# A change to a kernel

A Trainium2 kernel in raw Bass. Each change is traced through the code before it is run; then its result is given, and at the end why.

## The inputs

From the reference program:

~~~python
D_MODEL = 2048
BATCH = 1
SEQ = 256
DEPTH = 1
HEAD_DIM = 128
LRU_BLOCKS = 6
LRU_BD = 128
LRU_W = LRU_BLOCKS * LRU_BD
LRU_C = 8.0
CONV_W = 4
SWA_HEADS = 6
SWA_W = SWA_HEADS * HEAD_DIM
DILATED_PATTERNS = ((128, 1), (512, 4), (2048, 16))
SB_HEADS = 4
SB_W = SB_HEADS * HEAD_DIM
MIX_W = LRU_W + SWA_W + SB_W
IN_W = 2 * LRU_W + 3 * SWA_W + 3 * SB_W
Q_BLOCK = 128
REL_BUCKETS = 32
REL_MAX_DIST = 2048
PEER_HEADS = 8
PEER_NKEYS = 128
PEER_EXPERTS = PEER_NKEYS * PEER_NKEYS
PEER_DQ = 256
PEER_TOPK = 16
TOK_BLOCK = 128
NEG_INF = -1e30
EPS = 1e-6
kernel_name = "hybrid_lru_dilated_stickbreak_peer_block"
_drawn_inputs = setup_inputs
def setup_inputs(seed: int = 0) -> dict:
    key = jax.random.key(seed)
    ks = jax.random.split(key, 24)
    D = D_MODEL
    f32 = jnp.float32
    def nrm(k, shape, s):
        return jax.random.normal(k, shape, f32) * s
    u = jax.random.uniform(ks[13], (DEPTH, LRU_W), f32, minval=0.9, maxval=0.999)
    sig = u ** (1.0 / LRU_C)
    lam = jnp.log(sig) - jnp.log1p(-sig)
    return {
        "x": nrm(ks[0], (BATCH, SEQ, D), 1.0),
        "c": nrm(ks[1], (BATCH, D), 1.0),
        "w_mod": nrm(ks[2], (DEPTH, D, 6 * D), 0.5 * D ** -0.5),
        "b_mod": nrm(ks[3], (DEPTH, 6 * D), 0.02),
        "norm_mix": 1.0 + nrm(ks[4], (DEPTH, D), 0.02),
        "norm_ffn": 1.0 + nrm(ks[5], (DEPTH, D), 0.02),
        "w_in": nrm(ks[6], (DEPTH, D, IN_W), D ** -0.5),
        "conv_w": nrm(ks[7], (DEPTH, CONV_W, LRU_W), CONV_W ** -0.5),
        "conv_b": nrm(ks[8], (DEPTH, LRU_W), 0.02),
        "lru_w_rec": nrm(ks[9], (DEPTH, LRU_BLOCKS, LRU_BD, LRU_BD), LRU_BD ** -0.5),
        "lru_b_rec": nrm(ks[10], (DEPTH, LRU_W), 0.02),
        "lru_w_in": nrm(ks[11], (DEPTH, LRU_BLOCKS, LRU_BD, LRU_BD), LRU_BD ** -0.5),
        "lru_b_in": nrm(ks[12], (DEPTH, LRU_W), 0.02),
        "lru_lambda": lam,
        "rel_bias": nrm(ks[14], (REL_BUCKETS, SWA_HEADS), 0.1),
        "gnorm_lru": 1.0 + nrm(ks[15], (DEPTH, LRU_W), 0.02),
        "gnorm_swa": 1.0 + nrm(ks[16], (DEPTH, SWA_W), 0.02),
        "gnorm_sb": 1.0 + nrm(ks[17], (DEPTH, SB_W), 0.02),
        "w_out": nrm(ks[18], (DEPTH, MIX_W, D), MIX_W ** -0.5),
        "peer_wq": nrm(ks[19], (DEPTH, D, PEER_HEADS * PEER_DQ), D ** -0.5),
        "peer_subkeys": nrm(ks[20], (DEPTH, PEER_HEADS, 2, PEER_NKEYS, PEER_DQ // 2), (PEER_DQ // 2) ** -0.5),
        "peer_u": nrm(ks[21], (DEPTH, PEER_EXPERTS, D), D ** -0.5),
        "peer_v": nrm(ks[22], (DEPTH, PEER_EXPERTS, D), 1.0),
        "final_norm": 1.0 + nrm(ks[23], (D,), 0.02),
    }
def setup_inputs(seed=0):
    import zlib
    import numpy as np
    out = dict(_drawn_inputs(seed))
    spreads = {}
    factors = {'norm_mix': 3.73,
     'conv_b': 2.819,
     'lru_b_rec': 31.574,
     'lru_b_in': 24.613,
     'rel_bias': 3.337,
     'gnorm_lru': 96.27,
     'gnorm_swa': 99.625,
     'gnorm_sb': 124.255,
     'final_norm': 23.201,
     'norm_ffn': 18.718}
    for name, (base, spread) in spreads.items():
        noise = np.random.default_rng([zlib.crc32(name.encode()), seed]).standard_normal(out[name].shape)
        drawn = base * np.exp(spread * noise) if base else spread * noise
        out[name] = jnp.asarray(drawn.astype(out[name].dtype))
    for name, factor in factors.items():
        out[name] = (out[name] * factor).astype(out[name].dtype)
    return out
~~~

## The kernel

This version passes the check below. Parts that the changes do not touch are left out, as marked.

~~~python
from contextlib import ExitStack
import concourse.bass as bass
import numpy as np
from concourse import mybir
P = 128
F32 = mybir.dt.float32
F32R = mybir.dt.float32r
I32 = mybir.dt.int32
U32 = mybir.dt.uint32
ALU = mybir.AluOpType
ACT = mybir.ActivationFunctionType
AX = mybir.AxisListType
T = 256
TT = T // P
D = 2048
KD = D // P
EPS = 1e-6
LRU_N, SWA_H, SB_H = 6, 6, 4
CONV_W = 4
LRU_C = 8.0
HEAD_SCALE = 128.0 ** -0.5
PATTERNS = ((128, 1), (512, 4), (2048, 16))
BUCKETS, MAX_DIST = 32, 2048
NEG_INF = -1e30
TAKEN = -3.0e38
PEER_H, TOPK = 8, 16
HC = 2 * PEER_H
NB = 128
XA, QC, KC, VC, QB, KB, VB, GA, NZ = 0, 6, 10, 14, 18, 24, 30, 36, 42
N_OUT = NZ
N_WQ = N_OUT + KD
N_U = N_WQ + KD
W_RING = 4
N_SLAB = KD
M_G1 = 2 * KD
M_S2 = M_G1 + KD
M_C2 = M_S2 + KD
M_G2 = M_C2 + KD
M_ALL = M_G2 + KD
M_RING0 = 6
M_RING = 4
M_MID = 36
GB = 2
FIRST = 12
EARLY = 20
LAG = 24
NV = NB // GB
assert LAG % (4 * GB) == 0
TAILS = LAG // GB // 4
V_TAIL = NV - 4 * TAILS + 2
GT = 4
TQ = 4
TW = T // TQ
SPREADS = T // GT
HOT_RING = 4
PAR = {}
_at = 0
for _name, _n in (("c", KD), ("norm_mix", KD), ("norm_ffn", KD), ("final_norm", KD), ("b_mod", 6 * KD),
                  ("conv_w", CONV_W * LRU_N), ("conv_b", LRU_N), ("b_rec", LRU_N), ("b_in", LRU_N),
                  ("lam", LRU_N), ("gnorm", LRU_N + SWA_H + SB_H)):
    PAR[_name] = (_at, _n)
    _at += _n
N_PAR = _at
CST = {"ident": (0, P), "iota": (P, P)}
N_CST = 2 * P
MIX = {"after": (0, P), "strict": (P, T), "bar": (P + T, T), "times": (P + 2 * T, T)}
N_MIX = P + 3 * T
N_SHIFT = T + P
class Steps:
    def __init__(self, engine, sem):
        self.engine, self.sem, self.n = engine, sem, 0
    def did(self, ins):
        ins.then_inc(self.sem, 1)
        self.n += 1
        return self.n
    def settle(self, n=None):
        self.engine.wait_ge(self.sem, self.n if n is None else n)
def hybrid_block(nc, xT, par, cst, mixc, shifts, relb, wmod, wst, lruw, subk, vtab, rel_dram, gates_dram, res_dram, out):
    ctx = ExitStack()
    with ctx:
        def sem(name):
            return ctx.enter_context(nc.semaphore(name))
        base = (nc.sbuf_base + 31) // 32 * 32
        size = (nc.sbuf_usable_end - base) // 4 - 8
        ctx.enter_context(nc.sbuf_tensor("slab", [P, size], F32))
        def at(name, kb, shape, dt=F32):
            assert kb * 256 + int(np.prod(shape)) <= size, name
            return nc.alloc_sbuf_tensor_at(name, [P, *shape], dt, offset=base + int(kb * 1024))
# ... lines 89 to 97 left out
        wraw = at("wraw", 13.5, [W_RING, KD, P])
        wlo = at("wlo", 13.5, [W_RING, KD, P], F32R)
        hid = at("hid", 45.5, [KD, T])
        h_lo = at("h_lo", 45.5, [KD, T], F32R)
# ... lines 102 to 114 left out
        th = at("th", 115.5, [LRU_N, T])
        vs = at("vs", 121.5, [TT, SWA_H + SB_H, P])
        relbias = at("relbias", 131.5, [SWA_H, T])
        mix_sb = at("mix_sb", 145.5, [N_MIX])
        csil_row = at("csil_row", 149.5, [D])
        mod_ring = [at(f"mod_ring{i}", 157.5 + 8 * i, [D]) for i in range(M_RING)]
        lw = at("lw", 213.5, [2, LRU_N, P])
        zs0, zs1 = at("zs0", 205.5, [SB_H, T]), at("zs1", 209.5, [SB_H, P])
        e0, e1 = at("e0", 137.5, [SB_H, T]), at("e1", 211.5, [SB_H, P])
        sp0, sp1 = at("sp0", 141.5, [SB_H, T]), at("sp1", 189.5, [SB_H, P])
        yc = at("yc", 61.5 + QC, [SB_H, T])
        l1 = at("l1", 97.5, [SWA_H, T])
        l0 = at("l0", 109.5, [SWA_H, P])
        pt0 = at("pt0", 61.5 + QB, [SWA_H, T])
        pt1 = at("pt1", 61.5 + KB, [SWA_H, P])
        squares1 = at("squares1", 97.5, [KD, T])
        sq_ring = at("sq_ring", 61.5, [4, T])
        res = at("res", 189.5, [KD, T])
        h_hi = at("h_hi", 61.5, [KD, T], F32R)
        chi = at("chi", 173.5, [4, KD, P], F32R)
        qry = at("qry", 213.5, [4, T])
        eqs = at("eqs", 205.5, [PEER_H, T])
        k = 77.5
        score = at("score", k, [TT, HC, P]); k += 16
        left = at("left", k, [TT, HC, P]); k += 16
        cand = at("cand", k, [PEER_H, T]); k += 8
        cleft = at("cleft", k, [PEER_H, T]); k += 8
        subk_sb = at("subk_sb", k, [HC, P]); k += 8
        top_v = at("top_v", k, [TT, HC, TOPK]); k += 2
        top_i = at("top_i", k, [TT, HC, TOPK], U32); k += 2
        top_f = at("top_f", k, [TT, HC, TOPK]); k += 2
        best_i = at("best_i", k, [PEER_H, TOPK], I32); k += 0.5
        half_i = at("half_i", k, [PEER_H, TOPK], I32); k += 0.5
        half_f = at("half_f", k, [PEER_H, TOPK]); k += 0.5
        pick_t = at("pick_t", k, [TT, 3, PEER_H, TOPK]); k += 3
        assert k <= 157.5
        gstage = at("gstage", 85.5, [2, NB, TW])
        hot_a = at("hot_a", 173.5, [HOT_RING, GT, P])
        hot_b = at("hot_b", 181.5, [HOT_RING, GT, P])
        whi = at("whi", 77.5, [W_RING, KD, P], F32R)
        vraw = at("vraw", 109.5, [2 * GB, D])
        vlo = at("vlo", 109.5, [2 * GB, D], F32R)
        vhi = [at("vhi01", 141.5, [2, D], F32R)[:, j] for j in range(2)]
        vhi += [at("vhi23", 157.5, [2, D], F32R)[:, j] for j in range(2)]
        yacc = at("yacc", 173.5, [D])
        gring = at("gring", 181.5, [2, TQ, GB, TW])
        praw = at("praw", 185.5, [2, GB, T])
        plo = at("plo", 185.5, [2, GB, T], F32R)
        phi = at("phi", 189.5, [2, GB, T], F32R)
        act_u = at("act_u", 193.5, [LAG, T])
        y0 = at("y0", 141.5, [D])
        res2 = at("res2", 109.5, [KD, T])
        squares3 = at("squares3", 61.5, [KD, T])
        ps = ctx.enter_context(nc.psum_tensor("ps", [P, 8, 512], F32))
        def banks(b, *shape):
            n = int(np.prod(shape))
            flat = ps[:, b:b + (n + 511) // 512, :].rearrange("p a b -> p (a b)")[:, 0:n]
            names = "abcd"[:len(shape)]
            if len(shape) == 1:
                return flat
            return flat.rearrange(f"p ({' '.join(names)}) -> p {' '.join(names)}",
                                  **{names[i]: shape[i] for i in range(1, len(shape))})
        ps_w = [banks(0, T), banks(1, T)]
# ... lines 178 to 191 left out
        def pcol(name, i=0, n=None):
            a, w = PAR[name]
            return par_sb[:, a + i:a + i + (w - i if n is None else n)]
        def mixcol(name, i=0):
            a, w = MIX[name]
            return mix_sb[:, a + i:a + w]
# ... lines 198 to 205 left out
        def mod_tile(m):
            if m < M_G1:
                slot = m % M_RING0
                return (mod_first[:, slot] if slot < 4 else mod_ring[slot - 4][:]), s_m0[slot], (m // M_RING0 + 1) * 16
            slot, turn = m % M_RING, (m - M_G1) // M_RING
            return mod_ring[slot][:], s_m[slot], (turn + 1) * 16
        def tile_of(tensor, i):
            return tensor[:, bass.ds(i, 1)].rearrange("p o t -> p (o t)")
# ... lines 214 to 216 left out
        s_w = [sem(f"w_loaded{i}") for i in range(W_RING)]
# ... lines 218 to 222 left out
        s_dve, s_act = sem("dve_steps"), sem("act_steps")
# ... lines 224 to 230 left out
        s_modacc, s_modv, s_acc = sem("mod_tiles_added"), sem("mod_parts"), sem("slab_banks_done")
        s_wmm, s_wev = sem("chunk_products"), sem("chunks_evacuated")
        s_conv, s_gate, s_sig, s_a = sem("conv_done"), sem("gates_in_psum"), sem("sigmoids"), sem("a_and_tanh")
        s_var, s_sqrt, s_gelu = sem("lru_scale_squared"), sem("lru_scale"), sem("gate_branch_done")
        s_vt, s_vev = sem("v_transposed"), sem("v_evacuated")
        s_sl, s_slr, s_sm, s_se, s_sp = (sem("swa_logits"), sem("swa_logits_read"), sem("swa_shifted"),
                                         sem("swa_exp"), sem("swa_probs"))
        s_spt, s_spe, s_so = sem("swa_probs_transposed"), sem("swa_probsT_ready"), sem("swa_out")
        s_bz, s_bzr, s_bln, s_bsp = sem("sb_scores"), sem("sb_scores_read"), sem("sb_log"), sem("sb_softplus")
        s_baf, s_bx, s_bex, s_bp, s_bo = (sem("sb_after"), sem("sb_exponent"), sem("sb_expd"), sem("sb_weights"),
                                          sem("sb_out"))
        s_ya, s_yb, s_yc, s_y = sem("ya_ready"), sem("yb_ready"), sem("yc_ready"), sem("y_normed")
        s_sqk = sem("x1_tiles_squared")
        s_sc, s_scr = sem("peer_scores"), sem("peer_scores_read")
        s_gx, s_ge, s_pk, s_pkt, s_pkr = (sem("gate_shifted"), sem("gate_exp"), sem("picks_ready"),
                                          sem("picks_transposed"), sem("picks_read"))
        s_hot, s_gmm, s_gev = sem("one_hots"), sem("gates_spread"), sem("gates_staged")
        s_gst = [sem(f"gates_stored{q}") for q in range(TQ)]
        s_hhi, s_h1, s_h2 = sem("h_hi_tiles"), sem("h1_tiles"), sem("h2_tiles")
        s_chi, s_clo = sem("chunk_hi_halves"), sem("chunk_lo_halves")
        s_whi, s_wlo, s_vhi, s_vlo = sem("w_hi_ready"), sem("w_lo_ready"), sem("v_hi_ready"), sem("v_lo_ready")
        s_pm, s_phi, s_plo = sem("weights_ready"), sem("weights_hi_ready"), sem("weights_lo_ready")
        s_y0mm, s_vmm, s_yadd = sem("y0_group_products"), sem("y1_products"), sem("y1_added")
        s_y0e, s_yt, s_x2, s_o, s_st = (sem("y0_evacuated"), sem("y_transposed"), sem("x2_tiles"), sem("out_tiles"),
                                        sem("out_stored"))
        block = ctx.enter_context(nc.Block())
        def stretch(engine, n0, n1, body, per=4):
            if n1 - n0 >= 2 * per:
                assert (n1 - n0) % per == 0
                with engine.Fori(0, (n1 - n0) // per) as i:
                    for j in range(per):
                        body((n0 + j) % per, i * per + (n0 + j), i, n0 + j)
            else:
                for n in range(n0, n1):
                    body(n % per, n, 0, n)
        def turns(i, n, ring, per=4):
            return i * (per // ring) + (n // ring + 1)
        @block.sync
        def _(sp):
# ... lines 270 to 275 left out
            def load_mod(m):
                tile, loaded, _ = mod_tile(m)
                sp.dma_start(tile, wmod[m]).then_inc(loaded, 16)
            def load_w(slot, n):
                sp.dma_start(wraw[:, slot], wst[bass.ds(n, 1)].rearrange("o p k c -> (o p) k c")).then_inc(s_w[slot], 16)
            for kk in range(M_RING0 // 2):
                load_w(kk, kk)
# ... lines 283 to 297 left out
            for m in range(M_G1 + M_MID, M_G1 + M_MID + 2):
                sp.wait_ge(s_modacc, m - M_RING + 1)
                load_mod(m)
            sp.wait_ge(s_wmm, N_OUT + 2)
            sp.dma_start(subk_sb[:], subk).then_inc(s_subk, 16)
            for m in range(M_G1 + M_MID + 2, M_ALL):
                sp.wait_ge(s_modacc, m - M_RING + 1)
                load_mod(m)
            sp.wait_ge(s_wev, N_WQ)
            sp.dma_start(res_dram, res[:]).then_inc(s_spill, 16)
            def load_v(j, n):
                sp.dma_start(vraw[:, j], vtab[bass.ds(n, 1)].rearrange("o p d -> (o p) d")).then_inc(s_v[j], 16)
            def load_g(half, n):
                sp.dma_start(gring[:, half].rearrange("p q b t -> p q (b t)"),
                             gates_dram[:, :, bass.ds(n * GB, GB), :].rearrange("q a b t -> a q (b t)")).then_inc(s_g[half], 16)
            lead = LAG + W_RING
            for g in range(2):
                for n in range(N_U + LAG + g * GB, N_U + LAG + (g + 1) * GB):
                    sp.wait_ge(s_wmm, n - W_RING + 1)
                    load_w(n % W_RING, n)
                if g == 0:
# ... lines 319 to 323 left out
            def next_group(half, n):
                sp.wait_ge(s_pm, n - 1)
                load_g(half, n)
                sp.wait_ge(s_vmm, n * 4 - 4)
                for j in range(GB):
                    load_v(half * GB + j, n * GB + j)
            with sp.Fori(0, (NB - lead) // 4) as i:
                for g in range(2):
                    for j in range(GB):
                        n = N_U + lead + g * GB + j
                        sp.wait_ge(s_wmm, i * 4 + (n - W_RING + 1))
                        load_w(n % W_RING, i * 4 + n)
                    next_group(g, i * 2 + (2 + g))
            def load_tail(slot, n):
                sp.dma_start(wraw[:, slot].rearrange("p k c -> p (k c)"),
                             vtab[bass.ds(n, 1)].rearrange("o p d -> (o p) d")).then_inc(s_w[slot], 16)
            for g in range(2):
                for j in range(GB):
                    m = N_U + NB + g * GB + j
                    sp.wait_ge(s_wmm, m - W_RING + 1)
                    load_tail(m % W_RING, (V_TAIL + g) * GB + j)
                next_group(g, V_TAIL - 2 + g)
# ... lines 346 to 364 left out
        def _(pe):
            mm = nc.tensor.matmul
            flip = nc.tensor.transpose
            def three(dst, hi, lo, src_hi, src_lo, first, last):
                mm(dst, hi, src_hi, start=first, stop=False)
                mm(dst, hi, src_lo, start=False, stop=False)
                return mm(dst, lo, src_hi, start=False, stop=last)
            def chunk(j, n, i, k, src=hid, between=None, tiles=None, free=None):
                pe.wait_ge(s_wev, n - 1 if free is None else free)
                pe.wait_ge(s_w[j], turns(i, k, W_RING) * 16)
                for kk in range(KD):
                    if tiles:
                        pe.wait_ge(tiles[0], kk + 1)
                    r = mm(ps_w[k % 2], wraw[:, j, kk, :], src[:, kk, :], start=(kk == 0), stop=(kk == KD - 1))
                    if kk == KD - 1:
                        r.then_inc(s_wmm, 1)
                    if between:
                        between(kk)
            def sum_squares(dst, sq, tiles):
                for i, kk in enumerate(tiles):
                    r = mm(dst, ones[:], sq[:, kk, :], start=(i == 0), stop=(i == len(tiles) - 1))
                r.then_inc(s_ssq, 1)
# ... lines 387 to 403 left out
            for kk in range(N_SLAB):
                pe.wait_ge(s_w[kk % W_RING], (kk // W_RING + 1) * 16)
                pe.wait_ge(s_h1, kk + 1)
                for c in range(N_SLAB):
                    r = mm(ps_acc[c], wraw[:, kk % W_RING, c, :], hid[:, kk, :], start=(kk == 0 and c % 2 == 0),
                           stop=(kk == KD - 1), skip_group_check=True)
                    if kk == KD - 1 and c % 2 and c < N_SLAB - 1:
                        r.then_inc(s_acc, 1)
                r.then_inc(s_wmm, 1)
            chunk(16 % 4, 16, 0, 16, free=2)
            chunk(17 % 4, 17, 0, 17, free=4)
            def turn_values(first, rounds):
                for g, (z0, h0) in enumerate(rounds):
                    for i in range(4):
                        tt, h = first[g][i]
                        r = flip(ps_vt[g][:, i, :], z[:, z0 + h, tt * P:(tt + 1) * P], ident)
                    r.then_inc(s_vt, 1)
            pe.wait_ge(s_wev, 18)
            for h in range(SB_H):
                mm(ps_bz0[:, h, :], z[:, KC + h, 0:P], z[:, QC + h, :], start=True, stop=True)
# ... lines 424 to 453 left out
            r.then_inc(s_bo, 1)
            pe.wait_ge(s_wev, 30)
            pe.wait_ge(s_bx, 2)
            for h in range(SWA_H):
# ... lines 458 to 463 left out
            stretch(pe, 30, 36, chunk)
            pe.wait_ge(s_wev, 36)
            pe.wait_ge(s_slr, 2)
            turn_values([[(0, h) for h in range(4)], [(0, 4), (0, 5), (1, 0), (1, 1)], [(1, h) for h in range(2, 6)]],
# ... lines 468 to 490 left out
            def x1_square(tile, n, first=False, last=False):
                pe.wait_ge(s_sqk, n)
                r = mm(ps_ssq[2], ones[:], sq_ring[:, tile % 4, :], start=first, stop=last, skip_group_check=True)
                return r
            def out_chunk(j, n, i, k):
                chunk(j, n, i, k, tiles=(s_y,) if k == N_OUT else None)
                if k > N_OUT:
                    r = x1_square((k - N_OUT - 1) % 4, n - N_OUT, first=(k == N_OUT + 1 and isinstance(n, int)))
                    r.then_inc(s_ssq, 1)
# ... lines 500 to 506 left out
            def scores(hc):
                pe.wait_ge(s_wev, N_WQ + hc + 1)
                if hc >= 4:
                    pe.wait_ge(s_scr, hc - 3)
                for tt in range(TT):
                    r = mm(ps_sc[hc % 4][:, tt, :], qry[:, hc % 4, tt * P:(tt + 1) * P], subk_sb[:, hc, :],
                           start=True, stop=True)
                r.then_inc(s_sc, 1)
            def split_chunk(hc):
                n = N_WQ + hc
                if hc == 2:
                    pe.wait_ge(s_h, KD)
                pe.wait_ge(s_wev, n - 1)
                pe.wait_ge(s_clo, hc - 1)
                for kk in range(KD):
                    r = three(ps_w[n % 2], chi[:, (hc - 2) % 4, kk, :], wlo[:, n % W_RING, kk, :], h_hi[:, kk, :],
                              h_lo[:, kk, :], kk == 0, kk == KD - 1)
                r.then_inc(s_wmm, 1)
            for hc in range(HC):
                if hc < 2:
                    chunk((N_WQ + hc) % 4, N_WQ + hc, 0, N_WQ + hc, src=h32, tiles=None if hc else (s_h2,))
                else:
                    split_chunk(hc)
                if hc:
                    scores(hc - 1)
            def h2_chunk(j, n, i, k):
                chunk(j, n, i, k, src=h32)
            h2_chunk(N_U % 4, N_U, 0, N_U)
            scores(HC - 1)
            for n in range(N_U + 1, N_U + 4):
                h2_chunk(n % 4, n, 0, n)
            stretch(pe, N_U + 4, N_U + FIRST, h2_chunk)
            for tt in range(TT):
                pe.wait_ge(s_pk, tt + 1)
                for i in range(3):
                    r = flip(ps_spread[tt][:, i, :], pick_t[:, tt, i].rearrange("p h k -> p (h k)"), ident)
                r.then_inc(s_pkt, 1)
            pe.wait_ge(s_pkr, 2)
            def spread(r_, n, first=False):
                pe.wait_ge(s_hot, n + 1)
                if not first:
                    pe.wait_ge(s_gev, n - (HOT_RING - 1))
                for t in range(GT):
                    r = mm(ps_spread[r_][:, t, :], hot_a[:, r_, t, :], hot_b[:, r_, t, :], start=True, stop=True)
                r.then_inc(s_gmm, 1)
            per = SPREADS // (EARLY - FIRST)
            def chunk_and_spreads(j, n, i, k):
                def between(kk):
                    if (kk + 1) % (KD // per) == 0:
                        m = (k - N_U - FIRST) * per + kk // (KD // per)
                        spread(m % HOT_RING, i * (4 * per) + m, first=(m < HOT_RING and isinstance(n, int)))
                chunk(j, n, i, k, src=h32, between=between)
            for n in range(N_U + FIRST, N_U + FIRST + 4):
                chunk_and_spreads(n % 4, n, 0, n)
            stretch(pe, N_U + FIRST + 4, N_U + EARLY, chunk_and_spreads)
            def u_block(j, n, i, k):
                if k == N_U + EARLY:
                    pe.wait_ge(s_h, KD)
                pe.wait_ge(s_wlo, n - (N_U + EARLY - 1))
                pe.wait_ge(s_wev, n - 1)
                for kk in range(KD):
                    r = three(ps_w[k % 2], whi[:, j, kk, :], wlo[:, j, kk, :], h_hi[:, kk, :], h_lo[:, kk, :],
                              kk == 0, kk == KD - 1)
                r.then_inc(s_wmm, 1)
            for n in range(N_U + EARLY, N_U + LAG):
                u_block(n % 4, n, 0, n)
# ... lines 573 to 597 left out
            def from_v(g, n, m, **kw):
                v_group(g, n, (s_vlo, m * GB), v_ring[g * GB:g * GB + GB], **kw)
            def from_w(g, n, m, **kw):
                v_group(g, n, (s_wlo, m - (N_U + EARLY)), w_ring[g * GB:g * GB + GB], **kw)
# ... lines 602 to 613 left out
            def turn(i, last=False):
                for g in range(2):
                    from_v(g, i * 4 + (V_TAIL - 2 + g), i * 2 + (V_TAIL - 2 + g))
                for g in range(2):
                    from_w(g, i * 4 + (V_TAIL + g), i * (2 * GB) + (N_U + NB + g * GB), last=(last and g == 1))
# ... lines 619 to 623 left out
            for kk in range(KD):
                if kk >= 4:
                    pe.wait_ge(s_x2, kk - 3)
                flip(banks(kk % 4, TT, P)[:, 0, :], y0[:, kk * P:(kk + 1) * P], ident)
                flip(banks(kk % 4, TT, P)[:, 1, :], yacc[:, kk * P:(kk + 1) * P], ident).then_inc(s_yt, 1)
            for kk in range(KD):
                pe.wait_ge(s_sqk, KD + kk + 1)
# ... lines 631 to 633 left out
        def _(act):
            A = nc.scalar.activation
            own = Steps(act, s_act)
            act.wait_ge(s_par, 16)
            A(csil, pcol("c"), ACT.Exp, scale=-1.0).then_inc(s_silu_e, 1)
            own.did(A(tiny[0], pcol("lam"), ACT.Abs))
            own.settle()
            A(tiny[1], tiny[0], ACT.Exp, scale=-1.0).then_inc(s_lam, 1)
            for q in range(4):
                act.wait_ge(s_x[q], 16)
                A(squares0[:, 4 * q:4 * q + 4], x0[:, 4 * q:4 * q + 4], ACT.Square).then_inc(s_sq, 1)
            act.wait_ge(s_csps, 1)
            A(csil_row[:], ps_csil.rearrange("p k c -> p (k c)"), ACT.Copy).then_inc(s_csrow, 1)
            def root(n, m):
                act.wait_ge(s_ms, n)
                A(ms[:, 0:m, :], ms[:, 0:m, :], ACT.Sqrt).then_inc(s_root, 1)
            root(1, 1)
            act.wait_ge(s_relps, 1)
            A(rel_rows[:], ps[:, 0:SWA_H, 0:N_SHIFT], ACT.Copy).then_inc(s_relrow, 1)
            def load_w(slot, n):
                act.dma_start(wraw[:, slot], wst[bass.ds(n, 1)].rearrange("o p k c -> (o p) k c")).then_inc(s_w[slot], 16)
            def multiplied(j, n, i, k):
                act.wait_ge(s_wmm, n + 1)
                load_w(j, n + 4)
            for kk in range(KD):
# ... lines 659 to 662 left out
                A(hid[:, kk, :], hid[:, kk, :], ACT.Identity, bias=modv[:, 0, kk:kk + 1],
                  scale=coef[:, 0, kk:kk + 1]).then_inc(s_h1, 1)
            for n in (N_SLAB - 3, N_SLAB - 2):
                multiplied(n % 4, n, 0, n)
            for n in range(N_SLAB):
                if n < N_SLAB - 2:
                    act.wait_ge(s_acc, n // 2 + 1)
                elif n == N_SLAB - 2:
                    multiplied((N_SLAB - 1) % 4, N_SLAB - 1, 0, N_SLAB - 1)
                A(z[:, n], ps_acc[n], ACT.Copy).then_inc(s_wev, 1)
            def evac(j, n, i, k):
                multiplied(j, n, i, k)
                A(tile_of(z, n if k < GA else n - GA), ps_w[k % 2], ACT.Copy).then_inc(s_wev, 1)
            stretch(act, 16, 18, evac)
            def values(first, m):
                for g in range(m):
                    act.wait_ge(s_vt, first + g + 1)
                    if first == 0:
                        A(vs[:, g, SWA_H:], ps_vt[g], ACT.Copy).then_inc(s_vev, 1)
                    elif g == 0:
                        A(vs[:, 0, 0:4], ps_vt[0], ACT.Copy).then_inc(s_vev, 1)
                    elif g == 1:
                        own.did(A(vs[:, 0, 4:6], ps_vt[1][:, 0:2], ACT.Copy))
                        A(vs[:, 1, 0:2], ps_vt[1][:, 2:4], ACT.Copy).then_inc(s_vev, 1)
                    else:
                        A(vs[:, 1, 2:6], ps_vt[2], ACT.Copy).then_inc(s_vev, 1)
            values(0, 2)
            stretch(act, 18, 19, evac)
# ... lines 691 to 733 left out
            act.wait_ge(s_spt, 2)
            A(pt0[:, :, P:T], ps_pt1[:, 0], ACT.Copy).then_inc(s_spe, 1)
            A(pt1[:], ps_pt1[:, 1], ACT.Copy).then_inc(s_spe, 1)
            stretch(act, 41, 42, evac)
            act.wait_ge(s_wev, NZ)
            A(z[:, 0:LRU_N], z[:, 0:LRU_N], ACT.Gelu_apprx_tanh).then_inc(s_gelu, 1)
            act.wait_ge(s_yc, 1)
# ... lines 741 to 746 left out
            def square_tile(j, n, i, k):
                multiplied(j, n, i, k)
                act.wait_ge(s_wev, n + 1)
                if not (isinstance(n, int) and n < N_OUT + 4):
                    act.wait_ge(s_ssq, n - (N_OUT + 4) + 1 + 4)
                A(sq_ring[:, (k - N_OUT) % 4, :], tile_of(res, n - N_OUT), ACT.Square).then_inc(s_sqk, 1)
# ... lines 753 to 760 left out
            for kk in range(KD):
                A(h_hi[:, kk, :], hid[:, kk, :], ACT.Identity, bias=modv[:, 3, kk:kk + 1]).then_inc(s_hhi, 1)
            def score_out(hc):
                act.wait_ge(s_sc, hc + 1)
                A(score[:, :, hc, :], ps_sc[hc % 4], ACT.Copy).then_inc(s_scr, 1)
            def chunk_hi(hc):
                slot = (N_WQ + hc) % W_RING
                act.wait_ge(s_w[slot], turns(0, N_WQ + hc, W_RING) * 16)
                if hc == 4:
                    act.wait_ge(s_spill, 16)
                A(chi[:, (hc - 2) % 4], wraw[:, slot], ACT.Copy).then_inc(s_chi, 1)
            chunk_hi(2)
            for hc in range(HC):
                multiplied((N_WQ + hc) % 4, N_WQ + hc, 0, N_WQ + hc)
                if hc >= 4:
                    act.wait_ge(s_sc, hc - 3)
                A(qry[:, hc % 4, :], ps_w[hc % 2], ACT.Copy).then_inc(s_wev, 1)
                if hc:
                    score_out(hc - 1)
                if hc + 3 < HC:
                    chunk_hi(hc + 3)
            def gelu(n, k, b):
                act.wait_ge(s_wmm, n + 1)
                A(tile_of(act_u, b % LAG), ps_w[k % 2], ACT.Gelu_apprx_tanh).then_inc(s_wev, 1)
            def early_gelu(b):
                n = N_U + b
                multiplied(n % 4, n, 0, n)
                gelu(n, n, b)
            act.wait_ge(s_spill, 16)
            early_gelu(0)
            score_out(HC - 1)
            for b in range(1, FIRST):
                early_gelu(b)
                if b in (FIRST // 2 - 1, FIRST - 1):
                    tt = b // (FIRST // 2)
                    act.wait_ge(s_gx, tt + 1)
                    A(pick_t[:, tt, 2], pick_t[:, tt, 2], ACT.Exp).then_inc(s_ge, 1)
            for tt in range(TT):
                act.wait_ge(s_pkt, tt + 1)
                A(picks[:, :, tt * P:(tt + 1) * P], ps_spread[tt][:, 0:3], ACT.Copy).then_inc(s_pkr, 1)
            def w_hi(j, n, i, k):
                act.wait_ge(s_w[j], turns(i, k, W_RING) * 16)
                A(whi[:, j], wraw[:, j], ACT.Copy).then_inc(s_whi, 1)
            per = SPREADS // (EARLY - FIRST)
            for q in range(TQ):
                if q >= 2:
                    act.wait_ge(s_gst[q - 2], 16)
                for b in range(FIRST + 2 * q, FIRST + 2 * q + 2):
                    m0 = (b - FIRST) * per
                    with act.Fori(0, per // HOT_RING) as i:
                        for r_ in range(HOT_RING):
                            act.wait_ge(s_gmm, i * HOT_RING + (m0 + r_ + 1))
                            A(gstage[:, q % 2, :, bass.ds((i * HOT_RING + (m0 - q * 2 * per + r_)) * GT, GT)],
                              ps_spread[r_].rearrange("p t b -> p b t"), ACT.Copy).then_inc(s_gev, 1)
                    early_gelu(b)
                    if q == TQ - 1:
# ... lines 817 to 820 left out
            def v_hi(b, i, m):
                act.wait_ge(s_v[b], i * 16 + (m + 1) * 16)
                A(vhi[b], vraw[:, b], ACT.Copy).then_inc(s_vhi, 1)
            def p_hi(half_, n):
                act.wait_ge(s_pm, n + 1)
                A(phi[:, half_], praw[:, half_], ACT.Copy).then_inc(s_phi, 1)
            for n in range(N_U + EARLY + 2, N_U + LAG):
                w_hi(n % 4, n, 0, n)
# ... lines 829 to 856 left out
            def v_next(g, i, n, m):
                for j in range(GB):
                    v_hi(g * GB + j, i, m)
                p_hi(g, n)
            def w_next(g, i):
                for j in range(GB):
                    k = N_U + NB + g * GB + j
                    w_hi(k % 4, 0, i, k)
                p_hi(g, i * 4 + (V_TAIL + g))
# ... lines 866 to 875 left out
            for u in range(4):
                A(y0[:, u * 512:(u + 1) * 512], ps_y0[u], ACT.Copy).then_inc(s_y0e, 1)
            act.wait_ge(s_vmm, NV * 4)
            for kk in range(KD):
# ... lines 880 to 883 left out
        def _(dve):
            V = nc.vector
# ... lines 886 to 910 left out
            def add_mods(m0, m1):
                for m in range(m0, m1):
                    tile, loaded, count = mod_tile(m)
                    dve.wait_ge(loaded, count)
                    V.scalar_tensor_tensor(tile, tile, 1.0, csil_row[:], ALU.mult, ALU.mult,
                                           accum_out=mod_sum[:, m:m + 1]).then_inc(s_modacc, 1)
            def part_done(part, m0):
                dve.wait_ge(s_modacc, m0 + KD)
                V.tensor_tensor(modv[:, part, :], mod_sum[:, m0:m0 + KD], pcol("b_mod", part * KD, KD),
                                ALU.add).then_inc(s_modv, 1)
            dve.wait_ge(s_lam, 1)
            e, s_, s2, acc = tiny[1], tiny[2], tiny[3], tiny[4]
# ... lines 923 to 942 left out
            for kk in range(KD):
# ... lines 944 to 947 left out
                V.tensor_scalar(coef[:, 0, kk:kk + 1], mod_sum[:, 2 * kk:2 * kk + 1], scale1[:, kk:kk + 1],
                                pcol("norm_mix", kk, 1), ALU.add, ALU.mult).then_inc(s_coef, 1)
            def h_lower(hi, shift, base):
                for kk in range(KD):
                    dve.wait_ge(s_hhi, base + kk + 1)
                    V.scalar_tensor_tensor(h_lo[:, kk, :], hid[:, kk, :], modv[:, shift, kk:kk + 1],
                                           hi[:, kk, :].bitcast(F32), ALU.add, ALU.subtract).then_inc(s_h, 1)
            dve.wait_ge(s_relt, 16)
            dve.wait_ge(s_mix, 16)
            own.did(V.tensor_tensor(relbias[:], relbias[:], mixcol("bar").unsqueeze(1).to_broadcast([P, SWA_H, T]),
                                    ALU.add))
            dve.wait_ge(s_wev, LRU_N)
            for n in range(LRU_N):
                own.did(V.tensor_scalar(cx[:, n, :], z[:, XA + n, :], pcol("conv_w", 3 * LRU_N + n, 1),
# ... lines 962 to 977 left out
            def strict(w):
                return mixcol("strict")[:, 0:w].unsqueeze(1).to_broadcast([P, SB_H, w])
# ... lines 980 to 989 left out
            own.did(V.tensor_tensor(asq, rg[:], rg[:], ALU.mult)); own.settle()
            V.scalar_tensor_tensor(th[:], asq, 1.0, th[:], ALU.add, ALU.mult).then_inc(s_var, 1)
            add_mods(M_G1 + 13, M_G1 + 17)
            dve.wait_ge(s_sqrt, 1)
# ... lines 994 to 1005 left out
            def swa_shift(i, l, src, width):
                dve.wait_ge(s_sl, i + 1)
                V.scalar_tensor_tensor(l[:], src, HEAD_SCALE, relbias[:, :, T - width:T], ALU.mult,
                                       ALU.add).then_inc(s_slr, 1)
                dve.wait_ge(s_slr, i + 1)
                top = stat[:, 8 * i:8 * i + SWA_H]
                own.did(V.tensor_reduce(top, l[:], AX.X, ALU.max)); own.settle()
                V.tensor_tensor(l[:], l[:], top.unsqueeze(2).to_broadcast([P, SWA_H, width]),
                                ALU.subtract).then_inc(s_sm, 1)
            def swa_probs(i, l, width):
                dve.wait_ge(s_se, i + 1)
                times = mixcol("times", T - width).unsqueeze(1).to_broadcast([P, SWA_H, width])
                own.did(V.tensor_tensor(l[:], l[:], times, ALU.mult)); own.settle()
                tot = stat[:, 16 + 8 * i:16 + 8 * i + SWA_H]
                own.did(V.tensor_reduce(tot, l[:], AX.X, ALU.add)); own.settle()
                own.did(V.reciprocal(tot, tot)); own.settle()
                V.tensor_tensor(l[:], l[:], tot.unsqueeze(2).to_broadcast([P, SWA_H, width]), ALU.mult).then_inc(s_sp, 1)
# ... lines 1023 to 1029 left out
            dve.wait_ge(s_gelu, 1)
            dve.wait_ge(s_wmm, NZ)
            V.tensor_tensor(hid[:, 0:LRU_N], th[:], z[:, 0:LRU_N], ALU.mult).then_inc(s_ya, 1)
            dve.wait_ge(s_so, 1)
            V.tensor_copy(hid[:, 6:12], ps_so).then_inc(s_yb, 1)
            def y_tiles(mixer):
                for kk in range(*((0, 6), (6, 12), (12, 16))[mixer]):
                    src = hid[:, kk, :] if kk < 12 else yc[:, kk - 12, :]
                    V.scalar_tensor_tensor(hid[:, kk, :], src, pcol("gnorm", kk, 1), rstd[:, mixer, :], ALU.mult,
                                           ALU.mult).then_inc(s_y, 1)
            mean_root([(ps_ssq[0], 768), (ps_ssq[1], 768), (ps_ssq[2], 512)], 4, 2, y_tiles)
            def x1_tile(j, n, i, k):
                dve.wait_ge(s_wmm, n + 1)
                if k == N_OUT:
                    dve.wait_ge(s_res, 16)
                x_ = tile_of(res, n - N_OUT)
                V.scalar_tensor_tensor(x_, ps_w[k % 2], modv[:, 2, bass.ds(n - N_OUT, 1)], x_, ALU.mult,
                                       ALU.add).then_inc(s_wev, 1)
                m, left_ = M_G1 + M_MID, M_ALL - M_G1 - M_MID
                add_mods(m + (k - N_OUT) * left_ // KD, m + (k - N_OUT + 1) * left_ // KD)
# ... lines 1050 to 1060 left out
            h_lower(h_hi, 3, 0)
            def top16(rows):
                for vals, idx, src, rest in rows:
                    own.did(V.max(vals[:, 0:8], src))
                own.settle()
                for vals, idx, src, rest in rows:
                    own.did(V.match_replace(rest, vals[:, 0:8], src, TAKEN))
                    own.did(V.max_index(idx[:, 0:8], vals[:, 0:8], src))
                own.settle()
                for vals, idx, src, rest in rows:
                    own.did(V.max(vals[:, 8:16], rest))
                own.settle()
                for vals, idx, src, rest in rows:
                    own.did(V.max_index(idx[:, 8:16], vals[:, 8:16], rest))
            def chunk_lo(hc):
                slot = (N_WQ + hc) % W_RING
                dve.wait_ge(s_chi, hc - 1)
                V.tensor_tensor(wlo[:, slot], wraw[:, slot], chi[:, (hc - 2) % 4].bitcast(F32),
                                ALU.subtract).then_inc(s_clo, 1)
            chunk_lo(2)
            for hc in range(HC):
                if hc + 3 < HC:
                    chunk_lo(hc + 3)
                dve.wait_ge(s_scr, hc + 1)
                top16([(top_v[:, tt, hc], top_i[:, tt, hc], score[:, tt, hc], left[:, tt, hc]) for tt in range(TT)])
            own.settle()
            own.did(V.tensor_copy(top_f[:], top_i[:]))
            quad = [P, PEER_H, TOPK, TOPK]
            tri = [P, PEER_H, TOPK]
            c4 = cand[:].rearrange("p h (i j) -> p h i j", i=TOPK)
            e4 = eqs[:].rearrange("p h (i j) -> p h i j", i=TOPK)
            iota4 = iota[:, 0:TOPK].unsqueeze(1).unsqueeze(1).to_broadcast(quad)
            for tt in range(TT):
                tv = top_v[:, tt].rearrange("p (h c) k -> p h c k", c=2)
                tf = top_f[:, tt].rearrange("p (h c) k -> p h c k", c=2)
                gate = pick_t[:, tt, 2]
                own.did(V.tensor_tensor(c4, tv[:, :, 0].unsqueeze(3).to_broadcast(quad),
                                        tv[:, :, 1].unsqueeze(2).to_broadcast(quad), ALU.add))
                own.settle()
                top16([(gate[:, h], best_i[:, h].bitcast(U32), cand[:, h], cleft[:, h]) for h in range(PEER_H)])
                own.settle()
                own.did(V.tensor_copy(stat[:, 0:PEER_H], gate[:, :, 0])); own.settle()
                V.tensor_tensor(gate, gate, stat[:, 0:PEER_H].unsqueeze(2).to_broadcast(tri),
                                ALU.subtract).then_inc(s_gx, 1)
                for c in range(2):
# ... lines 1106 to 1113 left out
                    own.did(V.tensor_reduce(pick_t[:, tt, c], e4, AX.X, ALU.add)); own.settle()
                dve.wait_ge(s_ge, tt + 1)
                tot = stat[:, 8:8 + PEER_H]
                own.did(V.tensor_reduce(tot, gate, AX.X, ALU.add)); own.settle()
# ... lines 1118 to 1120 left out
            def one_hots(r_, n, first=False):
                if not first:
                    dve.wait_ge(s_gmm, n - (HOT_RING - 1))
                V.tensor_tensor(hot_a[:, r_], iota.unsqueeze(1).to_broadcast([P, GT, P]),
                                picks[:, 0, bass.ds(n * GT, GT)].unsqueeze(2).to_broadcast([P, GT, P]), ALU.is_equal)
                for t in range(GT):
                    b, g = (picks[:, i, bass.ds(n * GT + t, 1)] for i in (1, 2))
                    r = V.tensor_scalar(hot_b[:, r_, t, :], iota, b, g, ALU.is_equal, ALU.mult)
                r.then_inc(s_hot, 1)
# ... lines 1130 to 1134 left out
            def w_lo(j, n):
                dve.wait_ge(s_whi, n - (N_U + EARLY - 1))
                V.tensor_tensor(wlo[:, j], wraw[:, j], whi[:, j].bitcast(F32), ALU.subtract).then_inc(s_wlo, 1)
            def v_lo(b, n):
                dve.wait_ge(s_vhi, n + 1)
                V.tensor_tensor(vlo[:, b], vraw[:, b], vhi[b].bitcast(F32), ALU.subtract).then_inc(s_vlo, 1)
            def p_mul(half_, n, first=False):
                dve.wait_ge(s_g[half_], (n - half_) * 8 + 16)
                for j in range(GB):
                    b = n * GB + j
                    r = V.tensor_tensor(praw[:, half_, j].rearrange("p (q t) -> p q t", q=TQ),
                                        tile_of(act_u, b % LAG).rearrange("p (q t) -> p q t", q=TQ),
                                        gring[:, half_, :, j, :], ALU.mult)
                r.then_inc(s_pm, 1)
            def p_lo(half_, n):
                dve.wait_ge(s_phi, n + 1)
                V.tensor_tensor(plo[:, half_], praw[:, half_], phi[:, half_].bitcast(F32),
                                ALU.subtract).then_inc(s_plo, 1)
            for n in range(N_U + EARLY, N_U + LAG):
                w_lo(n % 4, n)
            own.did(V.memset(yacc[:], 0.0)); own.settle()
            for n in range(N_U + LAG, N_U + LAG + GB):
                w_lo(n % 4, n)
            dve.wait_ge(s_wev, N_U + GB)
            p_mul(0, 0)
            v_lo(0, 0)
            v_lo(1, 1)
            p_lo(0, 0)
            def add_y(n):
                for u in range(4):
                    dve.wait_ge(s_vmm, n * 4 + (u + 1))
                    y_ = yacc[:, u * 512:(u + 1) * 512]
                    if not isinstance(n, int) or n:
                        dve.wait_ge(s_yadd, n * 4 + (u - 3))
                    V.tensor_tensor(y_, y_, ps_y1[u % 2], ALU.add).then_inc(s_yadd, 1)
            def ahead(g, i, u_next=True, v_next=True):
                n = i * 2 + g
                if u_next:
                    for j in range(GB):
                        k = N_U + LAG + GB + g * GB + j
                        w_lo(k % 4, i * (2 * GB) + k)
                if v_next:
# ... lines 1177 to 1190 left out
            def v_next(g, n, m):
                p_mul(g, n)
                for j in range(GB):
                    v_lo(g * GB + j, m * GB + j)
                p_lo(g, n)
                add_y(n - 1)
            def w_next(g, n, m):
                p_mul(g, n)
                for j in range(GB):
                    w_lo((N_U + NB + g * GB + j) % 4, m + j)
                p_lo(g, n)
                add_y(n - 1)
# ... lines 1203 to 1209 left out
                w_next(g, NV - 2 + g, N_U + NB + 4 * (TAILS - 1) + g * GB)
            add_y(NV - 1)
            dve.wait_ge(s_back, 16)
            for kk in range(KD):
                dve.wait_ge(s_yt, kk + 1)
                V.scalar_tensor_tensor(res2[:, kk, :], banks(kk % 4, T), modv[:, 5, kk:kk + 1], res2[:, kk, :], ALU.mult,
                                       ALU.add).then_inc(s_x2, 1)
            mean_root([(banks(7, T), D)], 4 + 2 * KD, 4)
            for kk in range(KD):
                V.scalar_tensor_tensor(res2[:, kk, :], res2[:, kk, :], pcol("final_norm", kk, 1), rstd[:, 0, :],
                                       ALU.mult, ALU.mult).then_inc(s_o, 1)
        @block.gpsimd
        def _(pool):
            pool.wait_ge(s_relrow, 1)
            pool.dma_start(rel_dram.rearrange("h (p e) -> p h e", p=P), rel_rows[:]).then_inc(s_reld, 16)
            pool.wait_ge(s_reld, 16)
            pool.dma_start(relbias[:], rel_dram[:, P - 1:P - 1 + P * (N_SHIFT - 1)].rearrange(
                "h (p e) -> p h e", p=P)[:, :, 0:T]).then_inc(s_relt, 16)
            pool.wait_ge(s_spill, 16)
            pool.wait_ge(s_vmm, (NV - 2) * 4)
            pool.dma_start(res2[:], res_dram).then_inc(s_back, 16)
            for q in range(4):
                pool.wait_ge(s_o, 4 * q + 4)
                pool.dma_start(out[:, 4 * q:4 * q + 4], res2[:, 4 * q:4 * q + 4]).then_inc(s_st, 16)
            pool.wait_ge(s_st, 64)
def t5_bucket(dist):
    exact = BUCKETS // 2
    large = exact + (np.log(np.maximum(dist, 1) / exact) / np.log(MAX_DIST / exact) * (BUCKETS - exact)).astype(np.int32)
    return np.where(dist < exact, dist, np.minimum(large, BUCKETS - 1))
def constants():
    p = np.arange(P)[:, None]
    cst = np.zeros((P, N_CST + N_MIX), np.float32)
    def put(name, value):
        a, w = CST[name] if name in CST else (N_CST + MIX[name][0], MIX[name][1])
        cst[:, a:a + w] = value
    put("ident", np.eye(P))
    put("iota", np.arange(P)[None, :])
# ... lines 1247 to 1255 left out
def kernel(x, c, w_mod, b_mod, norm_mix, norm_ffn, w_in, conv_w, conv_b, lru_w_rec, lru_b_rec, lru_w_in, lru_b_in,
# ... lines 1257 to 1260 left out
    A = np.asarray
    def cols(v):
        return A(v).reshape(-1, P).T
# ... lines 1264 to 1267 left out
    def chunks(w):
        return A(w).reshape(KD, P, -1, P).transpose(2, 1, 0, 3)
# ... lines 1270 to 1292 left out
    aps = {k: nc.dram_tensor(k, v.shape, mybir.dt.from_np(v.dtype), kind="ExternalInput").ap() for k, v in arrays.items()}
    gates = nc.dram_tensor("gates_dram", (TQ, P, NB, TW), F32, kind="Internal").ap()
    rel = nc.dram_tensor("rel_dram", (SWA_H, P * N_SHIFT), F32, kind="Internal").ap()
    kept = nc.dram_tensor("x1_dram", (P, KD, T), F32, kind="Internal").ap()
    out = nc.dram_tensor("out", (P, KD, T), F32, kind="ExternalOutput").ap()
# ... lines 1298 to 1302 left out
~~~

## The check

Each version is built for the chip and then run in the instruction-level simulator with its race detector on. The run must end, and the outputs must be finite and agree with the reference within bounds. A version can fail by a data race, a semaphore race, a deadlock, NaN or inf, wrong values, a read of memory that it has not written, or a refusal by the build. The simulator fills memory that was never written with NaN and refuses most reads of bytes that still belong to an earlier tile.

## Change 1, to the kernel above

~~~diff
--- before.py
+++ after.py
@@ -41,8 +41,9 @@
 M_RING = 4
 M_MID = 36
 GB = 2
-FIRST = 12
-EARLY = 20
+PLAIN = 2
+FIRST = 16
+EARLY = 24
 LAG = 24
 NV = NB // GB
 assert LAG % (4 * GB) == 0
@@ -136,7 +137,8 @@
         eqs = at("eqs", 205.5, [PEER_H, T])
         k = 77.5
         score = at("score", k, [TT, HC, P]); k += 16
-        left = at("left", k, [TT, HC, P]); k += 16
+        left = at("left", k, [TT, 4, P]); k += 4
+        neg1 = at("neg1", k, [KD, P], F32R); k += 12
         cand = at("cand", k, [PEER_H, T]); k += 8
         cleft = at("cleft", k, [PEER_H, T]); k += 8
         subk_sb = at("subk_sb", k, [HC, P]); k += 8
@@ -148,6 +150,7 @@
         half_f = at("half_f", k, [PEER_H, TOPK]); k += 0.5
         pick_t = at("pick_t", k, [TT, 3, PEER_H, TOPK]); k += 3
         assert k <= 157.5
+        neg = [at("neg0", 149.5, [KD, P], F32R), neg1]
         gstage = at("gstage", 85.5, [2, NB, TW])
         hot_a = at("hot_a", 173.5, [HOT_RING, GT, P])
         hot_b = at("hot_b", 181.5, [HOT_RING, GT, P])
@@ -248,6 +251,8 @@
         s_gst = [sem(f"gates_stored{q}") for q in range(TQ)]
         s_hhi, s_h1, s_h2 = sem("h_hi_tiles"), sem("h1_tiles"), sem("h2_tiles")
         s_chi, s_clo = sem("chunk_hi_halves"), sem("chunk_lo_halves")
+        s_neg = sem("negated_hi_halves")
+        s_elo = [sem(f"early_lo_added{i}") for i in range(2)]
         s_whi, s_wlo, s_vhi, s_vlo = sem("w_hi_ready"), sem("w_lo_ready"), sem("v_hi_ready"), sem("v_lo_ready")
         s_pm, s_phi, s_plo = sem("weights_ready"), sem("weights_hi_ready"), sem("weights_lo_ready")
         s_y0mm, s_vmm, s_yadd = sem("y0_group_products"), sem("y1_products"), sem("y1_added")
@@ -531,11 +536,19 @@
                     scores(hc - 1)
             def h2_chunk(j, n, i, k):
                 chunk(j, n, i, k, src=h32)
+            def early_block(b):
+                n = N_U + b
+                pe.wait_ge(s_wev, n - 1)
+                pe.wait_ge(s_elo[b % 2], (b - PLAIN) // 2 * 16 + 16)
+                for kk in range(KD):
+                    r = three(ps_w[n % 2], chi[:, b % 2, kk, :], neg[b % 2][:, kk, :], h_hi[:, kk, :],
+                              h_lo[:, kk, :], kk == 0, kk == KD - 1)
+                r.then_inc(s_wmm, 1)
             h2_chunk(N_U % 4, N_U, 0, N_U)
             scores(HC - 1)
-            for n in range(N_U + 1, N_U + 4):
-                h2_chunk(n % 4, n, 0, n)
-            stretch(pe, N_U + 4, N_U + FIRST, h2_chunk)
+            h2_chunk((N_U + 1) % 4, N_U + 1, 0, N_U + 1)
+            for b in range(PLAIN, FIRST):
+                early_block(b)
             for tt in range(TT):
                 pe.wait_ge(s_pk, tt + 1)
                 for i in range(3):
@@ -784,13 +797,24 @@
                 A(tile_of(act_u, b % LAG), ps_w[k % 2], ACT.Gelu_apprx_tanh).then_inc(s_wev, 1)
             def early_gelu(b):
                 n = N_U + b
-                multiplied(n % 4, n, 0, n)
+                if b + W_RING < LAG:
+                    multiplied(n % 4, n, 0, n)
                 gelu(n, n, b)
+            def early_hi(b):
+                n = N_U + b
+                act.wait_ge(s_w[n % W_RING], turns(0, n, W_RING) * 16)
+                act.wait_ge(s_wmm, n - 1)
+                A(chi[:, b % 2], wraw[:, n % W_RING], ACT.Copy)
+                A(neg[b % 2][:], wraw[:, n % W_RING], ACT.Copy, scale=-1.0).then_inc(s_neg, 1)
             act.wait_ge(s_spill, 16)
+            early_hi(PLAIN)
             early_gelu(0)
             score_out(HC - 1)
+            early_hi(PLAIN + 1)
             for b in range(1, FIRST):
                 early_gelu(b)
+                if PLAIN + 1 < b + 1 < FIRST:
+                    early_hi(b + 1)
                 if b in (FIRST // 2 - 1, FIRST - 1):
                     tt = b // (FIRST // 2)
                     act.wait_ge(s_gx, tt + 1)
@@ -1082,7 +1106,7 @@
                 if hc + 3 < HC:
                     chunk_lo(hc + 3)
                 dve.wait_ge(s_scr, hc + 1)
-                top16([(top_v[:, tt, hc], top_i[:, tt, hc], score[:, tt, hc], left[:, tt, hc]) for tt in range(TT)])
+                top16([(top_v[:, tt, hc], top_i[:, tt, hc], score[:, tt, hc], left[:, tt, hc % 4]) for tt in range(TT)])
             own.settle()
             own.did(V.tensor_copy(top_f[:], top_i[:]))
             quad = [P, PEER_H, TOPK, TOPK]
@@ -1225,6 +1249,10 @@
             pool.wait_ge(s_reld, 16)
             pool.dma_start(relbias[:], rel_dram[:, P - 1:P - 1 + P * (N_SHIFT - 1)].rearrange(
                 "h (p e) -> p h e", p=P)[:, :, 0:T]).then_inc(s_relt, 16)
+            for b in range(PLAIN, FIRST):
+                pool.wait_ge(s_neg, b - PLAIN + 1)
+                pool.dma_start(neg[b % 2][:], wraw[:, (N_U + b) % W_RING],
+                               accum_op=ALU.add).then_inc(s_elo[b % 2], 16)
             pool.wait_ge(s_spill, 16)
             pool.wait_ge(s_vmm, (NV - 2) * 4)
             pool.dma_start(res2[:], res_dram).then_inc(s_back, 16)
~~~

### Trace

1. Hunks in order.
 - Constants: `PLAIN = 2`, `FIRST` 12→16, `EARLY` 20→24, and `LAG` stays 24.
 - `left` shrinks to `[TT, 4, P]`, and `neg1` takes the bytes behind it.
 - `neg0` goes at 149.5.
 - New semaphores `s_neg` and `s_elo[0..1]`.
 - PE: `early_block(b)` for b = 2..15 replaces plain chunks and reads `chi[:, b % 2]`, `neg[b % 2]`, `h_hi` and `h_lo`.
 - ACT: `early_hi` writes `chi` and `neg`, and `early_gelu` loads only while `b + W_RING < LAG`.
 - DVE: `left` is indexed by `hc % 4`.
 - Pool: 14 accumulating DMAs from `wraw` into `neg`.

2. Space for the new names. `left` is 2·4·128·4 = 4 KiB, 93.5 to 97.5. `neg1` is 16·128·4 = 8 KiB, 97.5 to 105.5, and `cand` starts at 109.5 as before. `pick_t` runs from 141 to 144. `neg0` covers 149.5 to 157.5, the bytes of `csil_row`. The last reader of `csil_row` is `add_mods` inside `x1_tile` on DVE. `h_lower` follows it on DVE, `split_chunk(2)` waits for `s_h` = KD, and `early_hi(2)` waits for a later product. That reuse is ordered.

3. Is `left` with four slots safe? Chunk hc+4 rewrites the slot with `match_replace`, after `top16` has run `own.settle()` behind its first `max` loop. That settle covers the final `max_index` of earlier chunks. The slot is free.

4. Is `chi`/`neg` overwritten too early? N_U = 74. `early_hi(2)` has n = 76 and waits for `s_wmm` ≥ 75, so chunks 0..74 are done, all split chunks among them. `early_hi(4)` waits for 77, so block 76 (b = 2, same slot) is done. `early_hi(15)` has n = 89 and waits for 88, so block 87 (b = 13) is done. This holds for every b. The `chi` write carries no increment, but the next ACT instruction increments `s_neg`, and the Trainium skill's PSUM page calls the ScalarE queue strict FIFO.

5. Does the accumulating DMA race? Pool waits for `s_neg` ≥ b−1. The PE waits for `s_elo[b % 2]` ≥ `(b - PLAIN) // 2 * 16 + 16`: 16 for b = 2 and 3, 32 for b = 4, 112 for b = 15, the seventh DMA of its parity. The DMA for b = 4 needs `early_hi(4)`, which needs product 76, which waited for `s_elo[0]` ≥ 16. Only one DMA per semaphore is in flight, so the skill's warning about two DMAs sharing a semaphore does not bite. `wraw` of block n is reloaded only after `s_wmm` ≥ n+1, behind that same wait.

6. Legality of that DMA. It accumulates and has an F32R destination, which counts as a cast. The DMA page ties both features to SWDGE, and this DMA is issued from gpsimd. The value is −hi + w, the low half. Whether combining both features meets a builder restriction, the Trainium skill does not say.

7. Can the prologue hang? ACT runs `early_hi(2)`, gelu 0, score 15, `early_hi(3)`, gelu 1, 2, 3, `early_hi(4)`. `early_hi(2)` needs chunk 74, whose weights were loaded at `multiplied(N_WQ + 12)`. `early_hi(3)` needs chunk 75, which waits for `s_wev` ≥ 74 and has it from the query loop. Gelu 2 and 3 need blocks whose halves are already issued. The middle trip b = 8 runs `early_hi(9)` once block 7 is done. The last is `early_hi(15)` after gelu 14. No cycle appears.

8. Loads at the end: `early_gelu(19)` loads block 23, n = 97. Blocks 98 onward come from sync, waiting for `s_wmm` ≥ n−3. Each block has one loader. The ACT lines around `w_hi` after `EARLY` are left out (817 to 820, 829 to 856), so how they behave when `EARLY == LAG` stays undecided. DVE's `w_lo` loop over `EARLY..LAG` is empty and the next one starts at 98 with a count of 1, which is consistent.

9. `hot_a` at 173.5 and `hot_b` at 181.5 share bytes with `chi` slots 0 and 1. The one-hots read `picks`, which ACT writes after `s_pkt`. The PE raises `s_pkt` after all early blocks. DVE's own wait for `s_pkr` is in left-out lines. Nothing printed contradicts that order.

10. What else moves with `FIRST`? Gelus before the picks now reach b = 15. The output is `tile_of(act_u, b % LAG)`. `act_u` starts at 193.5, one block is 256·4 = 1 KiB, so block b starts at 193.5 + b. With the old `FIRST = 12` the last such block was 11, ending at exactly 205.5. Now blocks 12, 13, 14 and 15 cover 205.5 to 209.5.

11. Who owns 205.5? `eqs = at("eqs", 205.5, [PEER_H, T])` is 8 KiB, up to 213.5, and was not moved. DVE uses it as `e4` for tt = 0 and tt = 1, after the increment of `s_gx`, with `V.tensor_reduce(pick_t[:, tt, c], e4, AX.X, ALU.add)` reading it.

12. Is ACT held until DVE has finished with `eqs`? The exps sit at b = 7 (tt = 0) and b = 15 (tt = 1). Before gelu 12 ACT has met only `s_gx` ≥ 1, and DVE raises that before the c loop that uses `e4` for tt = 0. The wait for `s_gx` ≥ 2 follows gelu 15. The other waits before gelu 12 are `s_wmm`, `s_w` and the loads.

13. Could the PE carry the order indirectly? `early_block(12)` waits for `s_wev` and `s_elo`, fed by ACT and Pool. The first PE wait on `s_pk` comes after block 15. No chain leads from DVE's last `e4` read to ACT's write of `act_u[12]`. Formerly block 12 was multiplied after `s_pk` ≥ 2 on the PE, which closed this. The access pair is unordered on every schedule.

14. Ranking: steps 2 to 5 and 7 close, step 6 leaves a small doubt about the build, and step 8 leaves unseen lines. The fault in 10 to 13 rests on printed lines: ACT gelu writes of blocks 12..15 against DVE's `eqs`. Values may be damaged too (pick indices or activations), but the race detector should report the unordered pair first. The forecast is a data race in SBUF at 205.5 to 209.5.

Verdict before the run: it fails with a data race (chance of passing: 4 in 100).

### Result

The version failed with a data race.

~~~text
RaceCondition: Single-core race (core 0)
WRITE(act_u_132) without proper synchronization with prior op READ(eqs_102) which is DVE instruction #592, but this WRITE is only synchronized with DVE instructions through #526.
Prior Instruction I-7578 : DVE TensorReduce wait:S[dve_steps]>=364 out=[dt.float32@pick_t_115_set+512:[[768, 128], [1, 128]]] in=[dt.float32@eqs_102_set:[[2048, 128], [16, 128], [1, 16]]] op=AluOpType.add axis=AxisListType.X  update:S[dve_steps]++1
Current Instruction I-5850 : ACT Activation wait:S[chunk_products]>=87 out=[dt.float32@act_u_132_set+3072:[[6144, 128], [1, 256]]] in=[dt.float32@ps_set:[[4096, 128], [1, 256]], 0, 1, 0] func=ActivationFunctionType.Gelu_apprx_tanh  update:S[chunks_evacuated]++1
~~~

## Trying a fix

Steps 10 to 13 found it. The write is gelu 12: +3072 is 12·256 and 87 is N_U + 13. DVE read #592 on `eqs` lies past the synchronized #526. `eqs` needs other bytes: `score` is dead once all `top16` calls settle.

~~~diff
--- before.py
+++ after.py
@@ -135,5 +135,5 @@
         chi = at("chi", 173.5, [4, KD, P], F32R)
         qry = at("qry", 213.5, [4, T])
-        eqs = at("eqs", 205.5, [PEER_H, T])
+        eqs = at("eqs", 77.5, [PEER_H, T])
         k = 77.5
         score = at("score", k, [TT, HC, P]); k += 16
~~~

`eqs` takes 77.5 to 85.5, the lower half of `score`. DVE has waited for every score evacuation and settled its reads before writing there; `gstage` starts at 85.5, and `whi` likely comes only after the picks. Blocks 12 to 15 then share nothing with `eqs`. The main risk is a second fault: the left-out ACT lines around `w_hi` and the late gelus may not allow `EARLY == LAG`. Chance of passing: 48 in 100.

The patched version failed with a data race.

~~~text
RaceCondition: Single-core race (core 0)
WRITE(yacc_127) without proper synchronization with prior op READ(hot_a_118) which is PE instruction #2897, but this WRITE is only synchronized with PE instructions through #2894.
Prior Instruction I-3886 :  PE Matmult wait:S[gates_staged]>=57 out=[dt.float32@ps_set+2048:[[4096, 128], [1, 128]]] in=[dt.float32@hot_b_119_set:[[2048, 128], [1, 128]], dt.float32@hot_a_118_set:[[2048, 128], [1, 128]]] start_tensor_calc=True stop_tensor_calc=True tile_size=(128, 128) tile_position=(0, 0) 
Current Instruction I-7868 : DVE Memset out=[dt.float32@yacc_127_set:[[2048, 128], [1, 2048]]] mode=Const constant=0  update:S[dve_steps]++1
~~~

### A second try, on top of the first

The first fault is gone; another that it hid shows. The message pairs the `V.memset(yacc[:], 0.0)` write at 173.5 with a `hot_a` read by PE #2897, its wait `gates_staged` at 57 marking spread 60. `yacc` lies exactly on `hot_a`, 8 KiB. Spreads 56 to 63 run inside block 23 now. DVE's one hold after the one-hots was its `w_lo` loop over `EARLY` to `LAG`, whose `s_whi` waits come from ACT; `EARLY = 24` empties it, so the memset follows PE only through #2894. The spreads have to end before the `yacc` memset, which `EARLY < LAG` supplies. A wait for `s_gmm` would guard the memset alone. `FIRST` moves along, because ACT walks 4 times 2 blocks from it.

~~~diff
--- before.py
+++ after.py
@@ -43,6 +43,6 @@
 GB = 2
 PLAIN = 2
-FIRST = 16
-EARLY = 24
+FIRST = 12
+EARLY = 20
 LAG = 24
 NV = NB // GB
~~~

Spreads end with block 19, and `w_lo` for blocks 20 to 23 again stands before the memset, as in the passing kernel. Blocks 2 to 11 keep the accumulating DMAs, `neg` and `chi`; loads still run to block 23. `act_u` block 11 ends at 205.5, and `eqs` stays at 77.5. The remaining risk is the later reuse of `neg0` by `vhi`, or values from the DMA-made low halves, neither yet reached by a run. Chance of passing: 84 in 100.

The patched version passed the check.

The pass confirms that the split early blocks, the accumulating DMAs and the low halves work for blocks 2 to 11; the patched version was not run on a chip. It restores the earlier order and gives up blocks 12 to 15 as early blocks. "would guard the memset alone" is false: every later DVE write would follow `s_gmm` at 64. That wait, before the memset, was the other place. The claim of "DVE's one hold" rests partly on left-out lines. With `FIRST = 12` the `eqs` move is likely unneeded.

## Why change 1 failed

The rule, from the Trainium skill's overview, is that engines are independent processors: when two share bytes and one of them writes, semaphores must order them, directly or through another engine. Before the change, `eqs` was protected by the PE, which multiplied block 12 only after its `s_pk` waits. A chip could be harmed: either engine can overwrite the other's data.

The second fault follows the same rule. An engine's write into reused memory must be ordered, directly or through another engine, after every other engine's last read of the old bytes. Before the change, the `w_lo` loop over `EARLY` to `LAG` waited for `s_whi`, and ACT's increments there likely came after it had waited for the spreads. An empty loop supplies no wait, and the engine's own `own.settle()` says nothing of the PE. Either restoring that loop or a wait for `s_gmm` to reach `SPREADS` supplies the order.

The trace in hindsight. The trace's forecast was right, and steps 10 to 13 decided it.
Step 12's "The other waits before gelu 12 are `s_wmm`, `s_w` and the loads" is false: `act.wait_ge(s_spill, 16)` and `score_out`'s `s_sc` wait also stand there. Neither follows the `e4` reads, so the conclusion holds.
Step 8 saw the empty `w_lo` loop and called what follows consistent, but passed over the `yacc` memset behind it. The first try moved `eqs` and met exactly that.
Step 6's doubt is settled: the version built. Whether the left-out ACT lines work with `EARLY == LAG`, which step 8 left open, the patched version does not show, because it sets `EARLY` back to 20.

To carry over. When a constant moves work ahead of a handoff between engines, recompute the last address that this work writes and find which aliased buffers are still in use. When it empties a loop, check which waits vanish before the next write to reused memory.
